# Reordering the opening phase of the block: input load, RMS norm, memory-query projection and block sums, with GpSimd work moved to VectorE

A Trainium2 kernel in Tile, reviewed for correctness before it was run.

## The reference

~~~python
import math
import jax, jax.numpy as jnp
from jax import lax
import numpy as np
D_MODEL = 1024
BATCH = 1
SEQ = 1024
DEPTH = 1
EPS = 1e-6
A_WIDTH = 768
A_GROUPS = 4
A_GROUP_DIM = A_WIDTH // A_GROUPS
CHUNK = 128
B_PATTERNS = ((128, 1), (512, 4), (2048, 16))
B_GROUPS = len(B_PATTERNS)
B_HEADS_PER_GROUP = 4
B_HEADS = B_GROUPS * B_HEADS_PER_GROUP
B_HEAD_DIM = 64
B_QKV_WIDTH = B_HEADS * B_HEAD_DIM
B_OUT_WIDTH = B_HEADS_PER_GROUP * B_HEAD_DIM
BLOCK = 128
MEM_LEN = 256
M_HEADS = 4
M_HEAD_DIM = 128
M_WIDTH = M_HEADS * M_HEAD_DIM
N_BRANCHES = 3
REL_BUCKETS = 32
REL_MAX_DISTANCE = 2048
IN_SIZES = (A_WIDTH, A_WIDTH, A_WIDTH,
            B_QKV_WIDTH, B_QKV_WIDTH, B_QKV_WIDTH, B_OUT_WIDTH,
            M_WIDTH, M_WIDTH,
            N_BRANCHES * D_MODEL)
IN_TOTAL = sum(IN_SIZES)
kernel_name = "hybrid_sgu_dilated_memory_block"
def rms_norm(x, w):
    xf = x.astype(jnp.float32)
    y = xf * lax.rsqrt(jnp.mean(xf * xf, axis=-1, keepdims=True) + EPS)
    return (y * w.astype(jnp.float32)).astype(x.dtype)
def layer_norm(x, w, b):
    xf = x.astype(jnp.float32)
    mu = jnp.mean(xf, axis=-1, keepdims=True)
    xc = xf - mu
    y = xc * lax.rsqrt(jnp.mean(xc * xc, axis=-1, keepdims=True) + EPS)
    return (y * w.astype(jnp.float32) + b.astype(jnp.float32)).astype(x.dtype)
def t5_causal_bucket(dist):
    max_exact = REL_BUCKETS // 2
    is_small = dist < max_exact
    df = jnp.maximum(dist, 1).astype(jnp.float32)
    large = max_exact + (jnp.log(df / max_exact) / math.log(REL_MAX_DISTANCE / max_exact)
                         * (REL_BUCKETS - max_exact)).astype(jnp.int32)
    large = jnp.minimum(large, REL_BUCKETS - 1)
    return jnp.where(is_small, dist, large)
def chunked_spatial_gating(u, v, w_s, b_s):
    bn, s, _ = u.shape
    nc = s // CHUNK
    causal = jnp.tril(jnp.ones((CHUNK, CHUNK), dtype=bool))
    w = jnp.where(causal[None], w_s, 0).astype(v.dtype)
    vc = v.reshape(bn, nc, CHUNK, A_GROUPS, A_GROUP_DIM)
    mixed = jnp.einsum('gts,bcsgd->bctgd', w, vc) + b_s.T.astype(v.dtype)[None, None, :, :, None]
    return u * mixed.reshape(bn, s, A_WIDTH)
def dilated_window_attention(q, k, v, bias_table, dilation, win_steps):
    bn, s, h, hd = q.shape
    L = s // dilation
    bd = bn * dilation
    def to_residue(t):
        return jnp.moveaxis(t.reshape((bn, L, dilation) + t.shape[2:]), 2, 1).reshape((bd, L) + t.shape[2:])
    def from_residue(t):
        t = t.reshape((bn, dilation, L) + t.shape[2:])
        return jnp.moveaxis(t, 1, 2).reshape((bn, s) + t.shape[3:])
    qs, ks, vs = to_residue(q), to_residue(k), to_residue(v)
    nb = -(-L // BLOCK)
    lp = nb * BLOCK
    pad = lp - L
    qb = jnp.pad(qs, ((0, 0), (0, pad), (0, 0), (0, 0))).reshape(bd, nb, BLOCK, h, hd)
    def kv_blocks(t):
        tp = jnp.pad(t, ((0, 0), (BLOCK, pad), (0, 0), (0, 0))).reshape(bd, nb + 1, BLOCK, h, hd)
        return jnp.concatenate([tp[:, :-1], tp[:, 1:]], axis=2)
    kb, vb = kv_blocks(ks), kv_blocks(vs)
    qi = jnp.arange(BLOCK)[:, None]
    kj = jnp.arange(2 * BLOCK)[None, :]
    step = qi + BLOCK - kj
    in_window = (step >= 0) & (step <= win_steps)
    key_pos = jnp.arange(nb)[:, None, None] * BLOCK - BLOCK + kj[None]
    valid = in_window[None] & (key_pos >= 0)
    bucket = t5_causal_bucket(jnp.maximum(step, 0) * dilation)
    bias = jnp.transpose(bias_table[bucket], (2, 0, 1)).astype(jnp.float32)
    scores = jnp.einsum('bnqhd,bnkhd->bnhqk', qb.astype(jnp.float32), kb.astype(jnp.float32)) * (hd ** -0.5)
    scores = jnp.where(valid[None, :, None], scores + bias[None, None], -1e30)
    m = jnp.max(scores, axis=-1, keepdims=True)
    p = jnp.exp(scores - m)
    l = jnp.sum(p, axis=-1)
    o = jnp.einsum('bnhqk,bnkhd->bnqhd', p, vb.astype(jnp.float32))
    o = o / jnp.transpose(l, (0, 1, 3, 2))[..., None]
    lse = jnp.transpose(m[..., 0] + jnp.log(l), (0, 1, 3, 2))
    o = o.reshape(bd, lp, h, hd)[:, :L]
    lse = lse.reshape(bd, lp, h)[:, :L]
    return from_residue(o), from_residue(lse)
def setup_inputs(seed: int = 0) -> dict:
    key = jax.random.key(seed)
    ks = jax.random.split(key, 22)
    f32 = jnp.float32
    n = lambda k, shape: jax.random.normal(k, shape, f32)
    return {
        "x": n(ks[0], (BATCH, SEQ, D_MODEL)),
        "mem": n(ks[1], (BATCH, MEM_LEN, D_MODEL)),
        "norm_w": 1.0 + 0.02 * n(ks[2], (D_MODEL,)),
        "w_in": n(ks[3], (D_MODEL, IN_TOTAL)) * D_MODEL ** -0.5,
        "gate_b": 0.01 * n(ks[4], (N_BRANCHES, D_MODEL)),
        "a_v_norm_w": 1.0 + 0.02 * n(ks[5], (A_WIDTH,)),
        "a_v_norm_b": 0.02 * n(ks[6], (A_WIDTH,)),
        "a_spatial_w": n(ks[7], (A_GROUPS, CHUNK, CHUNK)) * CHUNK ** -0.5,
        "a_spatial_b": 1.0 + 0.02 * n(ks[8], (A_GROUPS, CHUNK)),
        "b_q_norm_w": 1.0 + 0.02 * n(ks[9], (B_HEAD_DIM,)),
        "b_k_norm_w": 1.0 + 0.02 * n(ks[10], (B_HEAD_DIM,)),
        "rel_bias": 0.2 * n(ks[11], (REL_BUCKETS, B_HEADS)),
        "mem_norm_w": 1.0 + 0.02 * n(ks[12], (D_MODEL,)),
        "m_w_kv": n(ks[13], (D_MODEL, 2 * M_WIDTH)) * D_MODEL ** -0.5,
        "m_q_norm_w": 1.0 + 0.02 * n(ks[14], (M_HEAD_DIM,)),
        "m_k_norm_w": 1.0 + 0.02 * n(ks[15], (M_HEAD_DIM,)),
        "proj_a": n(ks[16], (A_WIDTH, D_MODEL)) * A_WIDTH ** -0.5,
        "proj_b": n(ks[17], (B_OUT_WIDTH, D_MODEL)) * B_OUT_WIDTH ** -0.5,
        "proj_m": n(ks[18], (M_WIDTH, D_MODEL)) * M_WIDTH ** -0.5,
        "w_out": n(ks[19], (D_MODEL, D_MODEL)) * D_MODEL ** -0.5,
    }
def reference(x, mem, norm_w, w_in, gate_b, a_v_norm_w, a_v_norm_b, a_spatial_w, a_spatial_b,
              b_q_norm_w, b_k_norm_w, rel_bias, mem_norm_w, m_w_kv, m_q_norm_w, m_k_norm_w,
              proj_a, proj_b, proj_m, w_out):
    bn, s, _ = x.shape
    split_at = np.cumsum(IN_SIZES)[:-1].tolist()
    for _layer in range(DEPTH):
        h = rms_norm(x, norm_w)
        proj = h @ w_in
        a_u, a_v, a_z, b_q, b_k, b_v, b_z, m_q, m_z, g = jnp.split(proj, split_at, axis=-1)
        u = jax.nn.gelu(a_u, approximate=False)
        vv = layer_norm(jax.nn.gelu(a_v, approximate=False), a_v_norm_w, a_v_norm_b)
        y_a = chunked_spatial_gating(u, vv, a_spatial_w, a_spatial_b) * jax.nn.silu(a_z)
        q = rms_norm(b_q.reshape(bn, s, B_HEADS, B_HEAD_DIM), b_q_norm_w)
        k = rms_norm(b_k.reshape(bn, s, B_HEADS, B_HEAD_DIM), b_k_norm_w)
        v = b_v.reshape(bn, s, B_HEADS, B_HEAD_DIM)
        outs, lses = [], []
        for gi, (window, dilation) in enumerate(B_PATTERNS):
            hs = slice(gi * B_HEADS_PER_GROUP, (gi + 1) * B_HEADS_PER_GROUP)
            o_g, lse_g = dilated_window_attention(q[:, :, hs], k[:, :, hs], v[:, :, hs],
                                                  rel_bias[:, hs], dilation, window // dilation)
            outs.append(o_g)
            lses.append(lse_g)
        o_all = jnp.stack(outs, axis=0)
        wts = jax.nn.softmax(jnp.stack(lses, axis=0), axis=0)
        y_b = jnp.sum(wts[..., None] * o_all, axis=0).reshape(bn, s, B_OUT_WIDTH).astype(x.dtype)
        y_b = y_b * jax.nn.silu(b_z)
        kv = rms_norm(mem, mem_norm_w) @ m_w_kv
        mk, mv = jnp.split(kv, 2, axis=-1)
        mq = rms_norm(m_q.reshape(bn, s, M_HEADS, M_HEAD_DIM), m_q_norm_w)
        mk = rms_norm(mk.reshape(bn, MEM_LEN, M_HEADS, M_HEAD_DIM), m_k_norm_w)
        mv = mv.reshape(bn, MEM_LEN, M_HEADS, M_HEAD_DIM)
        sc = jnp.einsum('bshd,bmhd->bhsm', mq.astype(jnp.float32), mk.astype(jnp.float32)) * (M_HEAD_DIM ** -0.5)
        pm = jax.nn.softmax(sc, axis=-1)
        y_m = jnp.einsum('bhsm,bmhd->bshd', pm, mv.astype(jnp.float32)).reshape(bn, s, M_WIDTH).astype(x.dtype)
        y_m = y_m * jax.nn.silu(m_z)
        gates = jax.nn.sigmoid((g.reshape(bn, s, N_BRANCHES, D_MODEL) + gate_b).astype(jnp.float32)).astype(x.dtype)
        merged = (gates[:, :, 0] * (y_a @ proj_a)
                  + gates[:, :, 1] * (y_b @ proj_b)
                  + gates[:, :, 2] * (y_m @ proj_m))
        x = x + merged @ w_out
    return x
_first_inputs = setup_inputs
def setup_inputs(seed=0):
    import zlib
    import numpy as np
    out = dict(_first_inputs(seed))
    spreads = {}
    factors = {'norm_w': 6.546,
     'gate_b': 8.0,
     'a_v_norm_w': 8.0,
     'a_v_norm_b': 8.0,
     'a_spatial_b': 8.0,
     'b_q_norm_w': 8.0,
     'b_k_norm_w': 8.0,
     'rel_bias': 8.0,
     'mem_norm_w': 8.0,
     'm_q_norm_w': 8.0,
     'm_k_norm_w': 8.0}
    for name, (base, spread) in spreads.items():
        noise = np.random.default_rng([zlib.crc32(name.encode()), seed]).standard_normal(out[name].shape)
        drawn = base * np.exp(spread * noise) if base else spread * noise
        out[name] = __import__('jax').numpy.asarray(drawn.astype(out[name].dtype))
    for name, factor in factors.items():
        out[name] = (out[name] * factor).astype(out[name].dtype)
    return out
_narrow_inputs = setup_inputs
def setup_inputs(seed=0):
    out = dict(_narrow_inputs(seed))
    wider = {'gate_b': 5.22,
     'a_v_norm_w': 5.71,
     'a_v_norm_b': 5.35,
     'a_spatial_b': 4.19,
     'b_q_norm_w': 3.09,
     'rel_bias': 3.08}
    for name, times in wider.items():
        mean = out[name].mean()
        out[name] = (mean + times * (out[name] - mean)).astype(out[name].dtype)
    return out
_drawn_inputs = setup_inputs
def setup_inputs(seed=0):
    import zlib
    import numpy as np
    out = dict(_drawn_inputs(seed))
    spreads = {}
    factors = {'b_k_norm_w': 2.738}
    for name, (base, spread) in spreads.items():
        noise = np.random.default_rng([zlib.crc32(name.encode()), seed]).standard_normal(out[name].shape)
        drawn = base * np.exp(spread * noise) if base else spread * noise
        out[name] = __import__('jax').numpy.asarray(drawn.astype(out[name].dtype))
    for name, factor in factors.items():
        out[name] = (out[name] * factor).astype(out[name].dtype)
    return out
~~~

## The kernel before

This version passed the check below.

Parts that the change does not touch are left out, as marked.

~~~python
import math
from collections import deque
from contextlib import ExitStack
import numpy as np
import concourse.bass as bass
import concourse.tile as tile
from concourse import mybir
from concourse.masks import make_identity
from concourse._compat import with_exitstack
F32 = mybir.dt.float32
F32R = mybir.dt.float32r
I32 = mybir.dt.int32
AF = mybir.ActivationFunctionType
ALU = mybir.AluOpType
AX = mybir.AxisListType
PSUM = bass.MemoryType.PSUM
DRAM = bass.MemoryType.DRAM
P = 128
D = 1024
S = 1024
KT = D // P
EPS = 1e-6
NEG = -1e30
DIL = (1, 4, 16)
MEM = 256
AW = 768
PW = 384
WW = 512
PAIRS = 21
WARM = 17
LAGS = (0, 2, 4, 6, 7)
MLAGS = (0, 1, 2, 4, 6, 8)
CLAGS = (0, 1, 2, 4)
MSTART = 9
CSTART = 22
CLATE = 30
@with_exitstack
def hybrid_block(
# ... lines 39 to 42 left out
    memT: bass.AP,
    w_mq: bass.AP,
    w_kv: bass.AP,
    w_n: bass.AP,
# ... lines 47 to 58 left out
):
    nc = tc.nc
    V, A, G, T = nc.vector, nc.scalar, nc.gpsimd, nc.tensor
    const = ctx.enter_context(tc.tile_pool(name="const", bufs=1))
    small = ctx.enter_context(tc.tile_pool(name="small", bufs=3))
    wpool = ctx.enter_context(tc.tile_pool(name="wpool", bufs=1))
    ps = ctx.enter_context(tc.tile_pool(name="ps", bufs=2, space=PSUM))
    dram = ctx.enter_context(tc.tile_pool(name="dram", bufs=1, space=DRAM))
    hstack = ExitStack()
    hpool = hstack.enter_context(tc.tile_pool(name="hpool", bufs=1))
    rpool = ctx.enter_context(tc.tile_pool(name="rpool", bufs=2, side="right"))
    ident = const.tile([P, P], F32, name="ident")
    make_identity(nc, ident)
    ones = const.tile([P, P], F32, name="ones")
    V.memset(ones, 1.0)
    eps_c = const.tile([P, 1], F32, name="eps_c")
    V.memset(eps_c, EPS)
    warm = const.tile([P, 1], F32, name="warm")
    A.activation(out=warm, in_=eps_c, func=AF.Sqrt)
    colt = const.tile([P, 32], F32, name="colt")
    nw, mw = colt[:, 0:8], colt[:, 8:16]
    lnw, lnb = colt[:, 20:26], colt[:, 26:32]
    wk, wmq, wmk = colt[:, 17:18], colt[:, 18:19], colt[:, 19:20]
    wq8 = const.tile([P, 1], F32, name="wq8")
    gb = const.tile([P, 24], F32, name="gb")
# ... lines 84 to 88 left out
    idle = ps.tile([P, 512], F32, name="idle", tag="sc")
    for _ in range(WARM):
        T.matmul(idle[:, :P], lhsT=ones, rhs=ones, start=True, stop=True)
    HH = hpool.tile([P, 3, 4, 512], F32R, name="HH")
    HL = hpool.tile([P, 3, 4, 512], F32R, name="HL")
    h12 = [rpool.tile([P, 4, 512], F32R, name=f"h12{c}", tag="r") for c in "hl"]
# ... lines 95 to 101 left out
    def page(shape, name, dtype=F32, tag="pg", **kw):
        return pages[-1].tile(shape, dtype, name=name, tag=tag, **kw)
    def rsqrt(a, n, scale):
        V.tensor_scalar(out=a, in0=a, scalar1=scale, scalar2=EPS, op0=ALU.mult, op1=ALU.add)
        y = small.tile([P, 32], F32, name="rs_y", tag="rs_y", bufs=2)[:, :n]
        t = small.tile([P, 32], F32, name="rs_t", tag="rs_t", bufs=2)[:, :n]
# ... lines 108 to 110 left out
        for it in range(3):
# ... lines 112 to 114 left out
            V.tensor_tensor(out=a if it == 2 else y, in0=y, in1=t, op=ALU.mult)
    def split(hi, lo, y, eng=None):
        A.copy(out=hi, in_=y)
        (eng or V).tensor_tensor(out=lo, in0=y, in1=hi.bitcast(F32), op=ALU.subtract)
    def raw(src, n, name):
        st = wpool.tile([P, WW], F32, name=f"ws_{name}", tag="ws", bufs=4)[:, :n]
        nc.sync.dma_start(out=st, in_=src)
        return st
    def parts(st, n, name, eng=None):
        hi = wpool.tile([P, WW], F32R, name=f"wh_{name}", tag="wh", bufs=9)[:, :n]
        lo = wpool.tile([P, WW], F32R, name=f"wl_{name}", tag="wl", bufs=9)[:, :n]
        split(hi, lo, st, eng)
        return hi, lo
    def piece(src, n, name):
        return parts(raw(src, n, name), n, name)
    def block(src, n, name):
        return [piece(src[:, k * n:(k + 1) * n], n, f"{name}_{k}") for k in range(KT)]
    def mm3(o, ah, al, bh, bl, first, last):
        T.matmul(o, lhsT=ah, rhs=bh, start=first, stop=False)
        T.matmul(o, lhsT=ah, rhs=bl, start=False, stop=False)
        T.matmul(o, lhsT=al, rhs=bh, start=False, stop=last)
    def load_cols(src, cw, name):
        n = cw // P
        kp = KT // n
        xs = []
        for i in range(n):
            xp = page([P, kp, cw], f"xs_{name}{i}")
            nc.sync.dma_start(out=xp, in_=src[:, i * kp * cw:(i + 1) * kp * cw].rearrange("p (k t) -> p k t", t=cw))
            xs.append(xp)
        return xs
    def squares(xs, cw, name, eng, levels=1):
        kp = KT // len(xs)
        kq = 512 // cw
        sqs = []
        for k in range(0, KT, kq):
            sq = wpool.tile([P, kq, cw], F32, name=f"xq_{name}{k}", tag="ws", bufs=4)
            A.activation(out=sq, in_=xs[k // kp][:, k % kp:k % kp + kq, :], func=AF.Square)
            sqs.append(sq)
        for _ in range(levels):
            h = len(sqs) // 2
            if h == 0:
                break
            for i in range(h):
                eng.tensor_tensor(out=sqs[i], in0=sqs[i], in1=sqs[h + i], op=ALU.add)
            sqs = sqs[:h]
        return [sq[:, k, :] for sq in sqs for k in range(kq)]
    def sum_squares(sqs, cw, name):
        pt = ps.tile([P, 512], F32, name=f"np_{name}", tag="tr")[:, :cw]
        for k, sq in enumerate(sqs):
            T.matmul(pt, lhsT=ones, rhs=sq, start=k == 0, stop=k == len(sqs) - 1)
        return pt
    def normalize(xs, pt, wcol, dst, cw, name, **kw):
        kp = KT // (cw // P)
        rs = page([P, 256], f"rs_{name}", **kw)[:, :cw]
        A.activation(out=rs, in_=pt, func=AF.Sqrt, scale=1.0 / D, bias=eps_c)
        V.reciprocal(out=rs, in_=rs)
        for k0 in range(0, KT, 4):
            xp, q = xs[k0 // kp], k0 % kp
            for k in range(4):
                V.scalar_tensor_tensor(out=xp[:, q + k, :], in0=xp[:, q + k, :], scalar=wcol[:, k0 + k:k0 + k + 1],
# ... lines 175 to 179 left out
    scr_q = dram.tile([S, 512], F32, name="scr_q")
    mss = const.tile([P, 32], F32, name="mss")
    cstack = ExitStack()
    cpool = cstack.enter_context(tc.tile_pool(name="cpool", bufs=1, side="right"))
    th_ = [cpool.tile([P, 4, 512], F32R, name=f"th{w}") for w in range(4)]
    tl_ = [cpool.tile([P, 4, 512], F32R, name=f"tl{w}") for w in range(4)]
    qstack, xstack = ExitStack(), ExitStack()
    qpool = qstack.enter_context(tc.tile_pool(name="qpool", bufs=2))
    pages.append(xstack.enter_context(tc.tile_pool(name="xpool", bufs=6, side="right")))
    widths = (128, 128, 256, 256, 256)
    xcs = []
    def load_x(i):
        o = sum(widths[:i]) * KT
        xcs.append(load_cols(xT[:, o:o + widths[i] * KT], widths[i], f"x{i}"))
    sq_ = {}
    def square_x(i):
        sq_[i] = squares(xcs[i], widths[i], f"x{i}", G if i in (2, 3) else V, int(i > 1))
    sm_ = {}
    def sum_x(i):
        sm_[i] = sum_squares(sq_[i], widths[i], f"x{i}")
    def norm_x(i):
        def dst(k0, xv):
            if i < 2:
# ... lines 203 to 209 left out
            return [tuple(h[:, 1:3, :, cs].rearrange("p b k t -> p k b t") for h in (HH, HL))
                    + (xv.rearrange("p k (b t) -> p k b t", b=2),)]
        normalize(xcs[i], sm_[i], nw, dst, widths[i], f"x{i}", tag="rs", bufs=2)
    def sums(a):
        if a == 0:
            b11, b21, b12, b22 = (xcs[i][0][:, k:k + 4, :] for i in (0, 1) for k in (0, 4))
        else:
            b11, b12, b21, b22 = (xcs[a + 1][i][:, :, t:t + P] for i in (0, 1) for t in (0, P))
        eng = G if a < 3 else V
        eng.tensor_tensor(out=b11, in0=b12, in1=b11, op=ALU.subtract)
        eng.tensor_tensor(out=b12, in0=b22, in1=b12, op=ALU.subtract)
        eng.tensor_tensor(out=b22, in0=b22, in1=b11, op=ALU.subtract)
        eng.tensor_tensor(out=b21, in0=b21, in1=b22, op=ALU.subtract)
        cs = slice(a * P, (a + 1) * P)
        for w, b in enumerate((b11, b22, b12, b21)):
            split(th_[w][:, :, cs], tl_[w][:, :, cs], b)
    def proj_mq(j, between=None):
        pt = ps.tile([P, 512], F32, name=f"pq_{j}", tag="pj", bufs=4)
        for k in range(KT):
            if k == 5 and between is not None:
                sum_x(between)
            ah, al = hx(k, j)
            mm3(pt, ah, al, wq_[k][0], wq_[k][1], k == 0, k == KT - 1)
        n = qpool.tile([P, 512], F32, name=f"qnat{j}", tag="qn")
        jk = qpool.tile([P, P], F32, name=f"qjk{j}", tag="jk")
        A.copy(out=n, in_=pt)
        for hd in range(4):
            A.activation(out=jk, in_=pt[:, hd * P:(hd + 1) * P], func=AF.Square,
                         accum_out=mss[:, 4 * j + hd:4 * j + hd + 1])
        A.dma_start(out=scr_q[j * P:(j + 1) * P, :], in_=n)
    load_x(0)
    load_consts()
    wraw = [raw(w_mq[:, k * 512:(k + 1) * 512], 512, f"mq{k}") for k in range(4)]
    load_x(1)
    square_x(0)
    wq_ = [parts(wraw[k], 512, f"mq{k}") for k in range(3)]
    sum_x(0)
    norm_x(0)
    wq_.append(parts(wraw[3], 512, "mq3"))
    square_x(1)
    for k in range(4, 8):
        wq_.append(parts(raw(w_mq[:, k * 512:(k + 1) * 512], 512, f"mq{k}"), 512, f"mq{k}", G if k >= 6 else V))
    load_x(2)
    load_x(3)
    sum_x(1)
    square_x(2)
    norm_x(1)
    proj_mq(0, between=2)
    norm_x(2)
    square_x(3)
    sums(0)
    proj_mq(4, between=3)
    norm_x(3)
    load_x(4)
    sums(1)
    square_x(4)
    proj_mq(1, between=4)
    norm_x(4)
    proj_mq(5)
    sums(2)
    proj_mq(2)
    sums(3)
    pages.pop()
    xstack.close()
    proj_mq(6)
    proj_mq(3)
    proj_mq(7)
    qstack.close()
    def prepare_left(load, extra, ready):
        w = {}
        def loads(*blocks):
            for b in blocks:
                w[b] = load((11, 21, 22, 12).index(b))
        def sums():
            w["s"] = extra()
            V.tensor_tensor(out=w["s"], in0=w[21], in1=w[22], op=ALU.add)
            V.tensor_tensor(out=w[21], in0=w[11], in1=w[21], op=ALU.subtract)
            V.tensor_tensor(out=w[11], in0=w["s"], in1=w[11], op=ALU.subtract)
        def last():
            V.tensor_tensor(out=w[12], in0=w[12], in1=w[11], op=ALU.subtract)
        return {"load": lambda: loads(11, 12, 21, 22), "11": lambda: loads(11), "12": lambda: loads(12),
                "2": lambda: loads(21, 22), "sums": sums, "last": last,
                1: lambda: ready(w[11], 1), 2: lambda: ready(w[12], 2), 3: lambda: ready(w[12], 3), 4: lambda: ready(w[22], 4), 5: lambda: ready(w["s"], 5),
                6: lambda: ready(w[11], 6), 7: lambda: ready(w[21], 7)}
    scr_qk = [dram.tile([S, 512], F32, name=f"scr_qk{g}") for g in range(3)]
    scr_v = [dram.tile([S, 256], F32, name=f"scr_v{g}") for g in range(3)]
    scr_off = dram.tile([P, 6 * P], F32, name="scr_off")
    scr_sw = dram.tile([P, 4 * P], F32, name="scr_sw")
    scr_av = dram.tile([S, AW], F32, name="scr_av")
# ... lines 299 to 301 left out
    avs = const.tile([P, 2 * KT], F32, name="avs")
    scr_us = [dram.tile([P, S], F32, name=f"scr_us{i}") for i in range(6)]
    scr_zm = dram.tile([4, P, S], F32, name="scr_zm")
    scr_zb = dram.tile([2, P, S], F32, name="scr_zb")
    scr_g = [[dram.tile([P, S], F32, name=f"scr_g{br}{dt}") for dt in range(KT)] for br in range(3)]
# ... lines 307 to 316 left out
    def ready(name):
        return lambda st, q: prepared.append(parts(st, 512, f"{name}_{q}"))
    ahead = []
    def add_steps(ps_):
# ... lines 321 to 332 left out
        nxt = len(ahead)
        steps.extend((n, step(*keys)) for keys in ((1,), (2,), ("sums", 6), (7, ("11",)), (5,), (4, ("12",)),
                                                   ("last", 3, ("2",))))
    tstack = ExitStack()
    tp = tstack.enter_context(tc.tile_pool(name="tp", bufs=1, side="right"))
    def load_raw(src, odd, name):
        if not odd:
            return raw(src, 512, name)
        st = tp.tile([P, 512], F32, name=f"wr_{name}", tag="wr", bufs=4)
        nc.sync.dma_start(out=st, in_=src)
        return st
    def prep_pair(i):
        add_steps([prepare_left(lambda q: load_raw(w_t[i][:, q * 512:(q + 1) * 512], i % 2, f"t{i}{q}"),
                                lambda: tp.tile([P, 512], F32, name=f"s1_{i}", tag="s1"), ready(f"t{i}"))])
    def prep_natural(b):
        add_steps([prepare_left(lambda q, kh=kh: load_raw(w_n[b, kh][:, q * 512:(q + 1) * 512], (b + (q in (1, 2))) % 2,
                                                          f"n{b}{kh}{q}"),
                                lambda kh=kh: (npool if kh else tp).tile([P, 512], F32, name=f"s1_n{b}{kh}", tag="s1"),
# ... lines 351 to 371 left out
    tab = const.tile([33, 12], F32, name="tab")
    scr_r = [dram.tile([4, PW], F32, name=f"scr_r{g}") for g in range(3)]
    scr_b = [dram.tile([P, 4 * PW], F32, name=f"scr_b{g}") for g in range(3)]
    with tc.tile_pool(name="npool", bufs=1, side="right") as npool:
        bst = npool.tile([P, KT, 3, 6], F32, name="bst")
# ... lines 377 to 384 left out
        def bias_load(g):
# ... lines 386 to 388 left out
            ohs.append(npool.tile([33, PW], F32, name=f"oh{g}", tag="oh") if g == 2 else
                       npool.tile([P, 512], F32, name=f"oh{g}", tag="sq", bufs=2)[0:33, :PW])
            nc.sync.dma_start(out=ohs[g], in_=onehot[:, g, :])
        def bias_rows(g):
            oh = ohs[g]
            pb = ps.tile([P, 512], F32, name=f"pb{g}", tag="tr")
# ... lines 395 to 399 left out
        def spatial_weights():
            sw, bsb = (npool.tile([P, 4, P], F32, name=n, tag="sq", bufs=2) for n in ("sw", "bsb"))
# ... lines 402 to 408 left out
            def half(h):
                prs = ps.tile([P, 512], F32, name=f"prs{h}", tag="tr")
                T.matmul(prs, lhsT=ones, rhs=sw.rearrange("p g t -> p (g t)"), start=True, stop=True)
                off = npool.tile([P, 3, P], F32, name=f"off{h}", tag="oh")
# ... lines 413 to 420 left out
        for b, targets in enumerate(naturals):
            o = [rpool.tile([P, 2, 1024], F32, name=f"on{b}{c}", tag="r") for c in range(2)]
            sa, sab, sc_ = (npool.tile([P, 1024], F32, name=f"ns{c}{b}", tag=f"s{c}") for c in ("a", "ab", "c"))
            ss = small.tile([P, 64], F32, name=f"nss{b}", tag="nss", bufs=2)
            ORD = {0: 0, 3: 1, 2: 2, 1: 3}
# ... lines 426 to 444 left out
            def finish(q, t):
                d = place(q)[:, 512 * t:512 * t + 512]
                _, c0, kind = targets[q // 2]
                if kind == "n":
                    sq = npool.tile([P, 512], F32, name=f"nsq{b}{q}{t}", tag="sq", bufs=2)
                    A.activation(out=sq, in_=d, func=AF.Square)
                    c = 16 * ORD[q] + 8 * t
                    later.append(lambda ss=ss: V.tensor_reduce(out=ss[:, c:c + 8],
                                                               in_=sq.rearrange("p (a d) -> p a d", d=64),
                                                               op=ALU.add, axis=AX.X))
                    if t == 1 and q in (3, 1):
                        later.append(lambda ss=ss, place=place, store=store:
                                     norm_store((0, 3) if q == 3 else (2, 1), ss, place, store))
                elif t == 1:
                    if kind == "a":
                        A.activation(out=place(q), in_=place(q), func=AF.Gelu)
                        later.append(lambda place=place, store=store: stats_store(q, c0, place, store))
                    else:
                        store(q)
            for q in range(7):
                w = take(2)
                rh, rl = rights[q]
                for t in range(2):
                    acc = ps.tile([P, 512], F32, name=f"n{b}_{q}{t}", tag="pj", bufs=4)
# ... lines 469 to 494 left out
        mv = small.tile([P, KT, 2], F32, name="mv", bufs=1)
# ... lines 496 to 503 left out
    with tc.tile_pool(name="ppool", bufs=1, side="right") as pp_:
        def silu2(z, o, name):
            th = pp_.tile([P, 512], F32, name=f"th_{name}", tag="th")
            A.activation(out=th, in_=z, func=AF.Tanh, scale=0.5)
            V.scalar_tensor_tensor(out=o, in0=th, scalar=1.0, in1=z, op0=ALU.add, op1=ALU.mult)
        def finish(kind, o, q, name):
            d = o[q // 2][:, 512 * (q % 2):512 * (q % 2) + 512]
            if kind[0] == "g":
                col = kind[1] * KT + kind[2] + q // 2
                A.activation(out=d, in_=d, func=AF.Tanh, scale=0.5, bias=gb[:, col:col + 1])
            elif kind[0] == "u" and q < 2:
                A.activation(out=d, in_=d, func=AF.Gelu)
            else:
                silu2(d, d, name)
# ... lines 518 to 522 left out
        def mem_load(c):
            xm[c] = pp_.tile([P, KT, P], F32, name=f"xm{c}", tag="o", bufs=3)
            nc.sync.dma_start(out=xm[c], in_=memT[:, c * S:(c + 1) * S].rearrange("p (k t) -> p k t", t=P))
        def mem_squares(c):
            sm[c] = squares([xm[c]], P, f"mem{c}", G)
        def mem_norm(c):
            cs = slice(c * P, (c + 1) * P)
# ... lines 530 to 535 left out
        mh, ml = (rpool.tile([P, KT, MEM], F32R, name=f"m{c}", tag="r") for c in "hl")
        for i, kind in enumerate(pairs):
            o = [pp_.tile([P, S], F32, name=f"o{i}{c}", tag="o", bufs=3) for c in range(2)]
            sa, sab, sc_ = (pp_.tile([P, 512], F32, name=f"s{c}{i}", tag=f"s{c}") for c in ("a", "ab", "c"))
# ... lines 540 to 543 left out
            for q in range(7):
                (lh, ll), = take(1)
                rh, rl = rights[q]
                acc = ps.tile([P, 512], F32, name=f"t{i}_{q}", tag="pj", bufs=4)
# ... lines 548 to 564 left out
    ypool = rstack.enter_context(tc.tile_pool(name="ypool", bufs=13, side="right"))
    pages.append(ypool)
    att = ExitStack()
    ap_ = att.enter_context(tc.tile_pool(name="att", bufs=2, side="right"))
    oscr = {g: dram.tile([S, 264], F32, name=f"oscr{g}") for g in (1, 2)}
    cring = []
    def cb_(j):
        if not cring:
            cring.extend(rpool.tile([P, 2, 3, 264], F32, name=f"cring{i}", tag="r") for i in range(2))
# ... lines 574 to 601 left out
    def load_bias(g):
        b = ap_.tile([P, 4, 256], F32, name=f"bias{g}", tag="bias")
# ... lines 604 to 607 left out
    def att_b(u, j):
# ... lines 609 to 614 left out
        W = nk * P
        c = Unit()
        def load():
            if j == 0:
                u.bias = load_bias(g)
            c.nat = ap_.tile([P, 512], F32, name=f"nat_{nm}", tag="nat", bufs=3)
            nc.sync.dma_start(out=c.nat, in_=rows(scr_qk[g], g, j))
            v = ap_.tile([P, 256], F32, name=f"v_{nm}", tag="v", bufs=6)
            nc.sync.dma_start(out=v, in_=rows(scr_v[g], g, j))
            u.v.append(v)
        def s0():
            pt = ps.tile([P, 512], F32, name=f"qkt_{nm}", tag="tr")
            for i in range(4):
                T.transpose(pt[:, i * P:(i + 1) * P], c.nat[:, i * P:(i + 1) * P], ident)
            if j % 4 == 0:
                u.prev = getattr(u, "cur", None)
                u.cur = (ap_.tile([P, 2, 512], F32R, name=f"kh_{nm}", tag="kh"),
                         ap_.tile([P, 2, 512], F32R, name=f"kl_{nm}", tag="kl") if split3 else None)
            c.prev, (c.kh, c.kl) = u.prev, u.cur
            qt, kt = pt[:, 0:256], pt[:, 256:512].rearrange("p (h t) -> p h t", h=2)
            c.qh = qh = ap_.tile([P, 256], F32R, name=f"qh_{nm}", tag="qh", bufs=3)
            kh = c.kh[:, :, kc:kc + P]
            if split3:
                c.ql = ap_.tile([P, 256], F32R, name=f"ql_{nm}", tag="ql", bufs=3)
                A.activation(out=qh, in_=qt, func=AF.Copy, scale=wq8)
                A.activation(out=kh, in_=kt, func=AF.Copy, scale=wk)
                V.scalar_tensor_tensor(out=c.ql, in0=qt, scalar=wq8, in1=qh.bitcast(F32),
                                       op0=ALU.mult, op1=ALU.subtract)
                V.scalar_tensor_tensor(out=c.kl[:, :, kc:kc + P], in0=kt, scalar=wk,
                                       in1=kh.bitcast(F32), op0=ALU.mult, op1=ALU.subtract)
            else:
                A.activation(out=qh.bitcast(F32), in_=qt, func=AF.Copy, scale=wq8)
                A.activation(out=kh.bitcast(F32), in_=kt, func=AF.Copy, scale=wk)
        def s1():
            c.pr = pr = ap_.tile([P, 4, 256], F32, name=f"pr_{nm}", tag="pr", bufs=4)
            c.ob = ob = ap_.tile([P, 264], F32, name=f"ob_{nm}", tag="ob", bufs=4)
            ng = small.tile([P, 4], F32, name=f"ng_{nm}", tag="ng")
            scs = []
            banks = [ps.tile([P, 512], F32, name=f"sc_{nm}{e}", tag="pj", bufs=4) for e in range(2)]
# ... lines 654 to 667 left out
            for hp in range(2):
                hs = (2 * hp, 2 * hp + 1)
                for h in hs:
                    V.tensor_tensor_reduce(out=pr[:, h, :W], in0=scs[h], in1=u.bias[:, h, 256 - W:256], op0=ALU.add,
                                           op1=ALU.max, scale=1.0, scalar=-3e38, accum_out=ob[:, 256 + h:257 + h])
                V.tensor_single_scalar(out=ng[:, 2 * hp:2 * hp + 2], in_=ob[:, 256 + 2 * hp:258 + 2 * hp], scalar=-1.0,
                                       op=ALU.mult)
                for h in hs:
                    A.activation(out=pr[:, h, :W], in_=pr[:, h, :W], func=AF.Exp, bias=ng[:, h:h + 1],
                                 accum_out=ob[:, 260 + h:261 + h])
        def s2():
            c.pT = ap_.tile([P, 2, 512], F32, name=f"pT_{nm}", tag="pT", bufs=2)
            for b in range(nk):
                p2 = ps.tile([P, 512], F32, name=f"pt_{nm}{b}", tag="sc")
# ... lines 682 to 684 left out
        def s3():
            po = ps.tile([P, 512], F32, name=f"po_{nm}", tag="tr")
# ... lines 687 to 701 left out
    def combine(j):
# ... lines 703 to 711 left out
        def weights():
            cb = c.cb
            mx = small.tile([P, 4], F32, name=f"mx{j}", tag="mx")
            c.ew = ew = small.tile([P, 3, 4], F32, name=f"ew{j}", tag="ew")
            dn = small.tile([P, 3, 4], F32, name=f"dn{j}", tag="dn")
            V.tensor_tensor(out=mx, in0=cb[:, 0, 256:260], in1=cb[:, 1, 256:260], op=ALU.max)
            V.tensor_tensor(out=mx, in0=mx, in1=cb[:, 2, 256:260], op=ALU.max)
            V.tensor_tensor(out=ew, in0=cb[:, :, 256:260], in1=mx.unsqueeze(1).to_broadcast([P, 3, 4]),
                            op=ALU.subtract)
            A.activation(out=ew, in_=ew, func=AF.Exp)
            V.tensor_tensor(out=dn, in0=ew, in1=cb[:, :, 260:264], op=ALU.mult)
            V.tensor_tensor(out=mx, in0=dn[:, 0], in1=dn[:, 1], op=ALU.add)
            V.tensor_tensor(out=mx, in0=mx, in1=dn[:, 2], op=ALU.add)
            V.reciprocal(out=mx, in_=mx)
            V.tensor_tensor(out=ew, in0=ew, in1=mx.unsqueeze(1).to_broadcast([P, 3, 4]), op=ALU.mult)
        def sums():
            cb = c.cb
            for g in range(3):
# ... lines 730 to 735 left out
        def turn():
            pt = ps.tile([P, 512], F32, name=f"yt{j}", tag="tr")
            for hp in range(2):
                T.transpose(pt[:, hp * P:(hp + 1) * P], c.cb[:, 0, hp * P:(hp + 1) * P], ident)
            if j % 4 == 0:
                yb.append([page([P, 2, 512], f"yb{j}{d}", F32R) for d in "hl"])
            t = slice(j % 4 * P, j % 4 * P + P)
            y = c.cb[:, 1, 0:256].rearrange("p (c t) -> p c t", t=P)
            V.scalar_tensor_tensor(out=y, in0=zbs[j // 4][:, :, t], scalar=0.5,
                                   in1=pt[:, :256].rearrange("p (c t) -> p c t", t=P), op0=ALU.mult, op1=ALU.mult)
            split(yb[j // 4][0][:, :, t], yb[j // 4][1][:, :, t], y)
            if j == 3:
                load_zb(1)
        return load, weights, sums, turn
    MSC = 1.0 / math.sqrt(128.0)
    um = Unit()
    ym, yb = [], []
    def kv_m():
        ss = small.tile([P, 64], F32, name="kss", tag="nss", bufs=2)
        nat = []
        um.kh = ap_.tile([P, 4, 256], F32R, name="mkh", tag="mkh", bufs=1)
        um.kl = ap_.tile([P, 4, 256], F32R, name="mkl", tag="mkl", bufs=1)
        def project(w, b, name):
            pt = ps.tile([P, 512], F32, name=f"{name}{b}", tag="pj", bufs=4)
            for k in range(KT):
                c = slice(b * P, (b + 1) * P)
                mm3(pt, mh[:, k, c], ml[:, k, c], w[k][0], w[k][1], k == 0, k == KT - 1)
                pump()
            return pt
        def turn(b):
            pt = ps.tile([P, 512], F32, name=f"kt_{b}", tag="tr")
            for h in range(4):
                T.transpose(pt[:, h * P:(h + 1) * P], nat[b][:, h * P:(h + 1) * P], ident)
            p3 = pt.rearrange("p (h t) -> p h t", t=P)
            o = um.kh[:, :, b * P:(b + 1) * P]
            A.activation(out=o, in_=p3, func=AF.Copy, scale=wmk)
            V.scalar_tensor_tensor(out=um.kl[:, :, b * P:(b + 1) * P], in0=p3, scalar=wmk,
                                   in1=o.bitcast(F32), op0=ALU.mult, op1=ALU.subtract)
        w = take(KT, KT)
        for b in range(2):
            pt = project(w, b, "pk")
            n = ap_.tile([P, 512], F32, name=f"knat{b}", tag="nat", bufs=3)
            sq = ap_.tile([P, 512], F32, name=f"ksq{b}", tag="yt", bufs=1)
            A.activation(out=sq, in_=pt, func=AF.Square)
            V.tensor_copy(out=n, in_=pt)
            V.tensor_reduce(out=ss[:, 4 * b:4 * b + 4], in_=sq.rearrange("p (a b) -> p a b", b=P), op=ALU.add, axis=AX.X)
            nat.append(n)
        rsqrt(ss[:, :8], 8, 1.0 / 128)
# ... lines 784 to 788 left out
        for b in range(2):
            pt = project(w, b, "pv")
            v = ap_.tile([P, 512], F32, name=f"mv_{b}", tag="mv")
            V.tensor_copy(out=v, in_=pt)
            um.v.append(v)
            turn(b)
    def att_m(j):
        nm = f"m{j}"
        c = Unit()
        def pl():
            c.nat = ap_.tile([P, 512], F32, name=f"mnat_{j}", tag="nat", bufs=3)
            nc.sync.dma_start(out=c.nat, in_=scr_q[j * P:(j + 1) * P, :])
        def pn():
            n3 = c.nat.rearrange("p (a b) -> p a b", b=P)
            G.tensor_tensor(out=n3, in0=n3, in1=mss[:, 4 * j:4 * j + 4].unsqueeze(2).to_broadcast([P, 4, P]), op=ALU.mult)
        def s0():
            pt = ps.tile([P, 512], F32, name=f"qt_{nm}", tag="tr")
            for h in range(4):
                T.transpose(pt[:, h * P:(h + 1) * P], c.nat[:, h * P:(h + 1) * P], ident)
            c.qh, c.ql = (wpool.tile([P, WW], F32R, name=f"q{d}_{nm}", tag="ws", bufs=4) for d in "hl")
            A.activation(out=c.qh, in_=pt, func=AF.Copy, scale=wmq)
            V.scalar_tensor_tensor(out=c.ql, in0=pt, scalar=wmq, in1=c.qh.bitcast(F32),
                                   op0=ALU.mult, op1=ALU.subtract)
        def s1():
            c.pr = [wpool.tile([P, 2, 256], F32, name=f"pr_{nm}{hp}", tag="wh", bufs=9) for hp in range(2)]
            st = small.tile([P, 8], F32, name=f"st_{nm}", tag="st")
            for hp in range(2):
                sc = ps.tile([P, 2, 256], F32, name=f"sc_{nm}{hp}", tag="pj", bufs=4)
                for e in range(2):
                    h = 2 * hp + e
                    r = slice(h * P, (h + 1) * P)
                    mm3(sc[:, e, :], c.qh[:, r], c.ql[:, r], um.kh[:, h, :], um.kl[:, h, :], True, True)
                V.tensor_reduce(out=st[:, 2 * hp:2 * hp + 2], in_=sc, op=ALU.max, axis=AX.X)
                V.tensor_single_scalar(out=st[:, 2 * hp:2 * hp + 2], in_=st[:, 2 * hp:2 * hp + 2], scalar=-MSC,
                                       op=ALU.mult)
                for e in range(2):
                    h = 2 * hp + e
                    A.activation(out=c.pr[hp][:, e, :], in_=sc[:, e, :], func=AF.Exp, bias=st[:, h:h + 1], scale=MSC,
                                 accum_out=st[:, 4 + h:5 + h])
                s = st[:, 4 + 2 * hp:6 + 2 * hp]
                V.reciprocal(out=s, in_=s)
                G.tensor_tensor(out=c.pr[hp], in0=c.pr[hp], in1=s.unsqueeze(2).to_broadcast([P, 2, 256]), op=ALU.mult)
        def s2():
            c.z = ap_.tile([P, 4, P], F32, name=f"zm{j}", tag="z")
            nc.sync.dma_start(out=c.z, in_=scr_zm[:, :, j * P:(j + 1) * P].rearrange("c p t -> p c t"))
            c.pT = [wpool.tile([P, WW], F32, name=f"pT_{nm}{b}", tag="wl", bufs=9) for b in range(2)]
            for b in range(2):
                p2 = ps.tile([P, 512], F32, name=f"pt_{nm}{b}", tag="sc")
# ... lines 837 to 839 left out
        def s3():
            po = ps.tile([P, 512], F32, name=f"po_{nm}", tag="tr")
# ... lines 842 to 848 left out
            y = ap_.tile([P, 4, P], F32, name=f"ymt{j}", tag="yt", bufs=1)
# ... lines 850 to 855 left out
    for g in range(3):
        u = Unit()
        u.g, u.v = g, []
        ug.append(u)
    rsqrt(mss, 32, 1.0 / 128)
    bs = schedule([(lambda g=g, j=j: att_b(ug[g], j)) for g in (2, 1, 0) for j in range(8)], LAGS)
    for t in range(MSTART):
# ... lines 863 to 880 left out
    t2 = rstack.enter_context(tc.tile_pool(name="t2", bufs=6, side="right"))
    VV = []
    def load_v(i):
        VV.append(t2.tile([P, KT, P], F32, name=f"VV{i}", tag="pg"))
# ... lines 885 to 888 left out
    tm = ctx.enter_context(tc.tile_pool(name="tm", bufs=1))
    astack = ExitStack()
    t1 = astack.enter_context(tc.tile_pool(name="t1", bufs=1))
    def p1(shape, name, tag, bufs, pool=None, dtype=F32):
        return (pool or t1).tile(shape, dtype, name=name, tag=tag, bufs=bufs)
# ... lines 894 to 907 left out
    def gates_b():
        w = []
        for i in range(2):
            t = slice(512 * i, 512 * i + 512)
            for dt in range(KT):
                while len(w) < min(dt + 3, KT):
                    w.append(piece(w_pb[len(w)], 2 * P, f"p1{len(w)}"))
                pp = ps.tile([P, 512], F32, name=f"pp1{dt}{i}", tag="pj", bufs=4)
# ... lines 916 to 925 left out
    def gates(br, wp, nk, ys, order=tuple(range(KT)), done=None):
# ... lines 927 to 937 left out
        for n, dt in enumerate(order):
# ... lines 939 to 941 left out
            for i in ((1, 0) if (br, dt) == (0, 7) else (0, 1)):
                t = slice(512 * i, 512 * i + 512)
                pp = ps.tile([P, 512], F32, name=f"pp{br}{dt}{i}", tag="pj", bufs=4)
# ... lines 945 to 950 left out
                (V if (br, dt) == (0, 7) else G).tensor_tensor(out=m, in0=m, in1=tg[:, t], op=ALU.add)
            if done is not None:
                done(dt)
    yav = []
    def vhat(i):
        for j in range(8):
            A.activation(out=VV[i][:, j, :], in_=VV[i][:, j, :], func=AF.Identity, scale=avs[:, j:j + 1],
                         bias=avs[:, KT + j:KT + j + 1])
    def spatial(i):
# ... lines 960 to 963 left out
        def half(h):
            if h == 0:
                if i < 2:
                    y = rpool.tile([P, 2, S], F32R, name=f"ya{i}", tag="r")
                    yav.append((y[:, 0, :], y[:, 1, :]))
                else:
                    yav.append(tuple((t2 if i + (d == "l") < 4 else ypool).tile([P, S], F32R, name=f"ya{d}{i}", tag="pg")
# ... lines 971 to 973 left out
            pm = ps.tile([P, 512], F32, name=f"mx{i}{h}", tag="sc")
# ... lines 975 to 996 left out
    tq = ctx.enter_context(tc.tile_pool(name="tq", bufs=1))
    pg = lambda pool: lambda n: pool.tile([P, 2, 512], F32R, name=n, tag="pg")
    mg = lambda n: p1([P, 2, 512], n, "mg", 8, tm, F32R)
    rp = []
    def half_r(n):
        if len(rp) % 2 == 0:
            rp.append(rpool.tile([P, 2, 2, 512], F32R, name=n, tag="r"))
# ... lines 1004 to 1011 left out
    PORDER = (1, 5, 3, 2, 6, 7, 4)
    left_o = {}
    osteps = {}
    def half_split(y, name):
        t = places.pop(0)(name)
        A.activation(out=t[:, 0, :], in_=y, func=AF.Copy, scale=0.5)
        V.scalar_tensor_tensor(out=t[:, 1, :], in0=y, scalar=0.5, in1=t[:, 0, :].bitcast(F32),
                               op0=ALU.mult, op1=ALU.subtract)
        return t
    def right_sums(dt):
        if dt < 4:
            return
        k = dt - 4
        b11, b12 = merged[k][:, 0:512], merged[k][:, 512:S]
        b21, b22 = merged[dt][:, 0:512], merged[dt][:, 512:S]
        eng = G if k < 3 else V
        right_o[1, k] = half_split(b11, f"ro1{k}")
        eng.tensor_tensor(out=b11, in0=b12, in1=b11, op=ALU.subtract)
        right_o[5, k] = half_split(b11, f"ro5{k}")
        right_o[3, k] = half_split(b22, f"ro3{k}")
        right_o[2, k] = half_split(b21, f"ro2{k}")
        eng.tensor_tensor(out=b12, in0=b22, in1=b12, op=ALU.subtract)
        eng.tensor_tensor(out=b22, in0=b22, in1=b11, op=ALU.subtract)
        eng.tensor_tensor(out=b21, in0=b21, in1=b22, op=ALU.subtract)
        late.extend(((6, k, b22), (7, k, b12), (4, k, b21)))
        if k < 2:
            right_late(3)
# ... lines 1039 to 1042 left out
    def left_o_steps(c, kh):
        def load(q):
            src = w_o[c, kh][:, q * 512:(q + 1) * 512]
            if kh == 0:
                return raw(src, 512, f"o{c}{kh}{q}")
            st = p1([P, 512], f"wr_o{c}{kh}{q}", "wr", 4, tq)
            nc.sync.dma_start(out=st, in_=src)
            return st
        def ready(st, q):
            n = 2 * PORDER.index(q) + kh
            if n < 9:
                left_o[q, kh] = parts(st, 512, f"o{c}{kh}{q}")
            else:
                t = spare[n - 9](f"wo{c}{kh}{q}")
# ... lines 1057 to 1059 left out
    def next_steps(c, n):
        for p in osteps[c]:
            for key in ((1,), ("sums", 5), (2, "last", 3), (), (6,), (7,), (4,))[n]:
                p[key]()
    def begin(c):
# ... lines 1065 to 1080 left out
    for c, j, n in jobs:
# ... lines 1082 to 1097 left out
        acc = ps.tile([P, 512], F32, name=f"po{c}{j}{q}", **(dict(tag="sc") if q in (2, 3) else dict(tag="pj", bufs=4)))[:, :256]
# ... lines 1099 to 1158 left out
def kernel(**inputs):
# ... lines 1160 to 1164 left out
    w = i["w_in"]
    au, av, az, bq, bk, bv, bz, mq, mz, gt = np.split(
        w, np.cumsum([768, 768, 768, 768, 768, 768, 256, 512, 512]).tolist(), axis=1)
    kv = i["m_w_kv"]
    w_kv = np.stack([_tiles(kv[:, :512]), _tiles(kv[:, 512:])])
# ... lines 1170 to 1183 left out
    col = lambda a: a.reshape(-1, P).T
    twice = lambda a: np.concatenate([a, a])[:, None]
    cols = np.concatenate([col(i["norm_w"]), col(i["mem_norm_w"]), twice(i["b_q_norm_w"]), twice(i["b_k_norm_w"]),
                           i["m_q_norm_w"][:, None], i["m_k_norm_w"][:, None],
# ... lines 1188 to 1201 left out
    for name, a in arrays.items():
        a = np.ascontiguousarray(a)
        feeds[f"in_{name}"] = a
        args.append(nc.dram_tensor(f"in_{name}", a.shape, _mybir.dt.from_np(a.dtype), kind="ExternalInput").ap())
    args.append(nc.dram_tensor("out_0", (S, D), _mybir.dt.float32, kind="ExternalOutput").ap())
# ... lines 1207 to 1211 left out
~~~

## The change

The opening phase should get the first projection matmuls running sooner. Only two weight pieces are loaded ahead of the first squares, and `tc.issue_after` keeps their ScalarE copies behind those squares, so the first norm is not delayed. The slower GpSimd adds and subtractions move to VectorE, and the query projections, norms and block sums are interleaved in a new order. The per-head query sums of squares become one ScalarE `Square` over the whole bank plus one VectorE `tensor_reduce`, in place of four accumulating activations.

~~~diff
--- before.py
+++ after.py
@@ -141,15 +141,16 @@
             xp = page([P, kp, cw], f"xs_{name}{i}")
             nc.sync.dma_start(out=xp, in_=src[:, i * kp * cw:(i + 1) * kp * cw].rearrange("p (k t) -> p k t", t=cw))
             xs.append(xp)
         return xs
+    last = [None]
     def squares(xs, cw, name, eng, levels=1):
         kp = KT // len(xs)
         kq = 512 // cw
         sqs = []
         for k in range(0, KT, kq):
             sq = wpool.tile([P, kq, cw], F32, name=f"xq_{name}{k}", tag="ws", bufs=4)
-            A.activation(out=sq, in_=xs[k // kp][:, k % kp:k % kp + kq, :], func=AF.Square)
+            last[0] = A.activation(out=sq, in_=xs[k // kp][:, k % kp:k % kp + kq, :], func=AF.Square)
             sqs.append(sq)
         for _ in range(levels):
             h = len(sqs) // 2
             if h == 0:
@@ -192,9 +193,9 @@
         o = sum(widths[:i]) * KT
         xcs.append(load_cols(xT[:, o:o + widths[i] * KT], widths[i], f"x{i}"))
     sq_ = {}
     def square_x(i):
-        sq_[i] = squares(xcs[i], widths[i], f"x{i}", G if i in (2, 3) else V, int(i > 1))
+        sq_[i] = squares(xcs[i], widths[i], f"x{i}", V, int(i > 2))
     sm_ = {}
     def sum_x(i):
         sm_[i] = sum_squares(sq_[i], widths[i], f"x{i}")
     def norm_x(i):
@@ -214,13 +215,12 @@
         if a == 0:
             b11, b21, b12, b22 = (xcs[i][0][:, k:k + 4, :] for i in (0, 1) for k in (0, 4))
         else:
             b11, b12, b21, b22 = (xcs[a + 1][i][:, :, t:t + P] for i in (0, 1) for t in (0, P))
-        eng = G if a < 3 else V
-        eng.tensor_tensor(out=b11, in0=b12, in1=b11, op=ALU.subtract)
-        eng.tensor_tensor(out=b12, in0=b22, in1=b12, op=ALU.subtract)
-        eng.tensor_tensor(out=b22, in0=b22, in1=b11, op=ALU.subtract)
-        eng.tensor_tensor(out=b21, in0=b21, in1=b22, op=ALU.subtract)
+        V.tensor_tensor(out=b11, in0=b12, in1=b11, op=ALU.subtract)
+        V.tensor_tensor(out=b12, in0=b22, in1=b12, op=ALU.subtract)
+        V.tensor_tensor(out=b22, in0=b22, in1=b11, op=ALU.subtract)
+        V.tensor_tensor(out=b21, in0=b21, in1=b22, op=ALU.subtract)
         cs = slice(a * P, (a + 1) * P)
         for w, b in enumerate((b11, b22, b12, b21)):
             split(th_[w][:, :, cs], tl_[w][:, :, cs], b)
     def proj_mq(j, between=None):
@@ -230,50 +230,51 @@
                 sum_x(between)
             ah, al = hx(k, j)
             mm3(pt, ah, al, wq_[k][0], wq_[k][1], k == 0, k == KT - 1)
         n = qpool.tile([P, 512], F32, name=f"qnat{j}", tag="qn")
-        jk = qpool.tile([P, P], F32, name=f"qjk{j}", tag="jk")
+        jk = qpool.tile([P, 512], F32, name=f"qjk{j}", tag="jk", bufs=1)
         A.copy(out=n, in_=pt)
-        for hd in range(4):
-            A.activation(out=jk, in_=pt[:, hd * P:(hd + 1) * P], func=AF.Square,
-                         accum_out=mss[:, 4 * j + hd:4 * j + hd + 1])
+        A.activation(out=jk, in_=pt, func=AF.Square)
+        V.tensor_reduce(out=mss[:, 4 * j:4 * j + 4], in_=jk.rearrange("p (a d) -> p a d", d=P), op=ALU.add, axis=AX.X)
         A.dma_start(out=scr_q[j * P:(j + 1) * P, :], in_=n)
     load_x(0)
     load_consts()
-    wraw = [raw(w_mq[:, k * 512:(k + 1) * 512], 512, f"mq{k}") for k in range(4)]
+    wraw = [raw(w_mq[:, k * 512:(k + 1) * 512], 512, f"mq{k}") for k in range(2)]
     load_x(1)
     square_x(0)
-    wq_ = [parts(wraw[k], 512, f"mq{k}") for k in range(3)]
     sum_x(0)
+    with tc.issue_after(last[0].ins):
+        wq_ = [parts(wraw[k], 512, f"mq{k}") for k in range(2)]
     norm_x(0)
-    wq_.append(parts(wraw[3], 512, "mq3"))
+    for k in range(2, 4):
+        wq_.append(parts(raw(w_mq[:, k * 512:(k + 1) * 512], 512, f"mq{k}"), 512, f"mq{k}"))
     square_x(1)
+    sum_x(1)
     for k in range(4, 8):
-        wq_.append(parts(raw(w_mq[:, k * 512:(k + 1) * 512], 512, f"mq{k}"), 512, f"mq{k}", G if k >= 6 else V))
+        wq_.append(parts(raw(w_mq[:, k * 512:(k + 1) * 512], 512, f"mq{k}"), 512, f"mq{k}"))
     load_x(2)
     load_x(3)
-    sum_x(1)
+    norm_x(1)
     square_x(2)
-    norm_x(1)
     proj_mq(0, between=2)
     norm_x(2)
     square_x(3)
-    sums(0)
     proj_mq(4, between=3)
     norm_x(3)
+    sums(0)
     load_x(4)
+    proj_mq(1)
+    square_x(4)
     sums(1)
-    square_x(4)
-    proj_mq(1, between=4)
+    proj_mq(5)
+    proj_mq(2, between=4)
     norm_x(4)
-    proj_mq(5)
+    proj_mq(6)
     sums(2)
-    proj_mq(2)
+    proj_mq(3)
     sums(3)
     pages.pop()
     xstack.close()
-    proj_mq(6)
-    proj_mq(3)
     proj_mq(7)
     qstack.close()
     def prepare_left(load, extra, ready):
         w = {}
~~~

## The check

The check is the build for the chip, then a run in the instruction-level simulator with its race detector on. The run must end, and the outputs must be finite and agree with the reference within bounds. The ways it can end:

A. it passes
B. a data race: two accesses to the same memory (SBUF, PSUM or DRAM) that nothing orders, a PSUM bank conflict among them
C. a semaphore race: a wait that different increments can meet, or an increment or clear that is not ordered with a wait and can change what the wait sees
D. deadlock or hang: instructions wait on each other for ever, whether the build finds the cycle, the simulator stops, or the run times out
E. NaN or inf turns up in an output or on the way
F. wrong values: finite, but they differ from the reference by more than the check allows
G. a read of memory that was never written or still holds another tile's data, or an access out of bounds
H. the build refuses the kernel: no space, an operand or instruction that the hardware rules do not allow, or a check of the builder such as low-precision accumulation
I. the chip stops the program with an error

## The review, before the run

**SBUF space.** This is the least trusted place. `jk` grows from two slots of 512 B to one slot of 2 KiB, so `qpool` rises from 5 to 6 KiB per partition while the phase is already full.
- Pools open at that point: `wpool` 22 x 2 KiB = 44, `hpool` 48, `rpool` 16, `cpool` 64, `xpool` 6 x 4 + 2 x 1 = 26, `qpool` 6. Together they take 204 KiB.
- The visible `const` and `small` tiles add about 3.1 KiB with 32-byte padding, giving about 207.1 KiB.
- The Trainium skill's page "SBUF — State Buffer" gives about 208 KiB usable, so it fits with less than 1 KiB spare.
- Coarser padding, or tiles in the omitted lines, could exceed that. `bufs=1` looks sized to this margin, since a second slot would not fit.

**Slots of `ws` (4).** The first writes now run raw0, raw1, two squares of x0, raw2, raw3, two squares of x1, raw4 to raw7, then four squares each for x2, x3 and x4.
- The first four take the four free slots. The x0 squares therefore wait for no weight split, and the `issue_after` edge (ScalarE copies after the last x0 square) cannot close a cycle.
- raw slots are freed by `split`, which needs `wh`/`wl`. Eight of nine are used.
- Squares are freed by `sum_x`. The x2 squares fill all four slots with no reduction, and `sum_x(2)` inside `proj_mq(0, between=2)` frees them. That call needs `wq_[0..7]`, whose raw tiles come earlier.
- x3 waits for `sum_x(2)` and x4 for `sum_x(3)`. Both precede in code, so no cycle.

**Pages (6).** x0 and x1 take one each, x2 and x3 two each. `load_x(4)` needs two more. `sums(0)`, the last reader of x0 and x1, stands before `load_x(4)` and depends on nothing from x4. Safe.

**PSUM.** `tr` 2 + `sc` 2 + `pj` 4 = 8 banks. Each `sum_x` bank is released by its `norm_x` before a third is needed. `sum_x(between)` interrupts a projection group but writes another bank, so its `start` clears no bits of that group. The "PSUM — Partial Sum Buffer" page of the Trainium skill limits that clear to one bank. Safe.

**Data order.**
- `proj_mq(0)` follows `norm_x(0)`; 4 follows `norm_x(1)`; 1 and 5 follow `norm_x(2)`; 2 and 6 follow `norm_x(3)`; 3 and 7 follow `norm_x(4)`.
- `square_x(4)` and its sum inside `proj_mq(2, between=4)` precede the in-place `norm_x(4)`.
- `sums(a)` overwrites x pages in place, but only after the norm has filled `HH`/`HL`. `sums(3)` precedes `xstack.close()`, and `proj_mq(7)` touches no page.

**`jk` with one slot.** The ScalarE square j+1 waits for the VectorE reduce j, which needs only square j. Safe.

**Shapes.** `jk.rearrange("p (a d) -> p a d", d=P)` is [128, 4, 128] reduced to `mss[:, 4 * j:4 * j + 4]`, the same form as in `kv_m`. With `levels=0` for x2, eight [128, 256] slices feed the ones-matmul, with start and stop taken from `len(sqs)`. Correct. All 32 `mss` columns are still written before `rsqrt(mss, 32, ...)`.

**`last` and `issue_after`.** `last[0]` holds the second x0 square when the block opens. `last` in `mm3` and in `prepare_left` is local and does not disturb the list. Later `squares` calls for the memory only overwrite its entry. The edge adds order on one engine and removes no semaphore; the copies and the square share no tile.

**Engine moves and numerics.** The in-place `V.tensor_tensor` calls use identical input and output patterns, all starting at partition 0. Arithmetic stays fp32; only the summation order of squares changes, which is rounding level. No low-precision accumulation appears.

Chances: A 85%, B 1%, C 1%, D 4%, E 0.5%, F 2%, G 1%, H 5%, I 0.5%.

Forecast: A.

## The result

The version passed the check. It also gave the right result on a Trainium2 chip.

## An earlier try

An earlier version of this change deadlocked:

~~~text
DeadlockException: Deadlock detected!
Tile xq_x00_146 (needed by I-147, InstActivation from kernel.py::152) is waiting for a slot of tag 'ws' of pool 'wpool' (bufs=4); all of that tag's slots are held by ws_mq0_136, ws_mq1_138, ws_mq2_140, ws_mq3_142.
Tile xs_x40_390 (needed by I-391, InstDMACopy from kernel.py::142) is waiting for a slot of tag 'pg' of pool 'xpool' (bufs=6); all of that tag's slots are held by xs_x00_130, xs_x10_144, xs_x20_227, xs_x21_229, xs_x30_231, xs_x31_233.
If the tiles on a line above must be live at the same time, raise bufs= for their tag or give some of them another tag.
  line 1206, in kernel: with _tile.TileContext(nc) as tc:
~~~

From that version to this one:

~~~diff
--- before.py
+++ after.py
@@ -232,25 +232,27 @@
             mm3(pt, ah, al, wq_[k][0], wq_[k][1], k == 0, k == KT - 1)
         n = qpool.tile([P, 512], F32, name=f"qnat{j}", tag="qn")
         jk = qpool.tile([P, 512], F32, name=f"qjk{j}", tag="jk", bufs=1)
         A.copy(out=n, in_=pt)
         A.activation(out=jk, in_=pt, func=AF.Square)
         V.tensor_reduce(out=mss[:, 4 * j:4 * j + 4], in_=jk.rearrange("p (a d) -> p a d", d=P), op=ALU.add, axis=AX.X)
         A.dma_start(out=scr_q[j * P:(j + 1) * P, :], in_=n)
     load_x(0)
     load_consts()
-    wraw = [raw(w_mq[:, k * 512:(k + 1) * 512], 512, f"mq{k}") for k in range(4)]
+    wraw = [raw(w_mq[:, k * 512:(k + 1) * 512], 512, f"mq{k}") for k in range(2)]
     load_x(1)
     square_x(0)
     sum_x(0)
     with tc.issue_after(last[0].ins):
-        wq_ = [parts(wraw[k], 512, f"mq{k}") for k in range(4)]
+        wq_ = [parts(wraw[k], 512, f"mq{k}") for k in range(2)]
     norm_x(0)
+    for k in range(2, 4):
+        wq_.append(parts(raw(w_mq[:, k * 512:(k + 1) * 512], 512, f"mq{k}"), 512, f"mq{k}"))
     square_x(1)
     sum_x(1)
     for k in range(4, 8):
         wq_.append(parts(raw(w_mq[:, k * 512:(k + 1) * 512], 512, f"mq{k}"), 512, f"mq{k}"))
     load_x(2)
     load_x(3)
     norm_x(1)
     square_x(2)
     proj_mq(0, between=2)
~~~

## Which parts matter

Each of these was run through the same check:

- the change without its part at lines 234 to 238 (from `jk = qpool.tile([P, P], F32, name=f"qjk{j}", tag="jk")`) of the kernel before: passed the check

## Why

**The `ws` slots and the `issue_after` edge.** This is the place an earlier try decides. Tag `ws` of `wpool` has four slots. In that try the order in code was: four weight loads (`ws_mq0` to `ws_mq3`), `load_x(1)`, `square_x(0)`, `sum_x(0)`, then the `parts` of all four weights inside `with tc.issue_after(last[0].ins):`.

The holders, the four raw weights, therefore came first and took every slot. The waiter, `xq_x00`, came next. The last readers of the raw weights came after it.

`last[0]` is the second square of x0. The `A.copy` in each `split` was tied behind that square, the square waited for a slot, and the slots waited for those copies. That is the first line of the tool text. The second line, `xs_x40` waiting for a page, reads as a consequence. The pages of x0 and x1 are released only after `sums(0)`, which needs `norm_x(0)`, which needs the squares of x0.

This version loads `for k in range(2)` ahead. For x0, `cw` is 128 and `kq` is 4, so `range(0, KT, kq)` yields two squares. Two raw weights and two squares make exactly four tiles. Both squares of x0 get a slot without waiting for a gated copy, and the edge closes no cycle. Weights 2 and 3 are now loaded after the block and carry no edge.

The diff between the two versions holds only this, so moving weights 2 and 3 out cured the deadlock. The kernel before also had four raw weights ahead of `square_x(0)` and passed. It had no edge, so the splits were ready work that could run first. The present order without the edge was not run. Three weights ahead was not run either. By reading, the first four matmuls of `sum_x(0)` could free the first square's slot, so that case is not clearly a deadlock.

**Later users of `ws`.** The four squares of x2 fill the tag, since `int(i > 2)` gives no reduction there. `sum_x(2)` inside `proj_mq(0, between=2)` frees them. It needs nothing from x3. For x3 and x4 the VectorE adds free two of the four squares, and `sum_x(3)` and `sum_x(4)` free the other two.

**Pages.** x0 and x1 take one each, x2 and x3 two each, which is six. The tool text lists these same six as holders. `sums(0)`, the last user of x0 and x1, needs nothing from x4, so `load_x(4)` gets its two slots.

**Projections.** Blocks 1 and 5 follow `norm_x(2)`, 2 and 6 follow `norm_x(3)`, and 3 and 7 follow `norm_x(4)`. A projection placed ahead of its norm in code would have read `HH` and `HL` too early. No such version was run.

**`jk` and `mss`.** One `jk` slot is enough: the next square waits for the `V.tensor_reduce` of the trip before, which needs only its own square. The eight calls cover j = 0 to 7, so all 32 columns are written. The kernel with this part taken back also passed, so the part is neither needed for the pass nor harmful to it.

**Space.** The pass shows that `qpool` at 6 KiB fits. It does not show how much room is left, because some tiles stand in omitted lines.

**GpSimd to VectorE.** The operands stay the same and in-place patterns coincide. The pass supports the values; no run isolates this part.

## On a chip

The result shown includes a right run on a Trainium2 chip, so little is left open about values. Nothing shown gives timings, so whether the new order is faster stays open. The `issue_after` edge carries no data, by the code: the gated copies and the square share no tile.

## The review in hindsight

The forecast was right. The step that decided it was the count of `ws`: "The first four take the four free slots. The x0 squares therefore wait for no weight split". That is exactly the difference between this version and the earlier try that deadlocked.

The ranking is open to question, since an earlier try of this change deadlocked. The review named SBUF space as "the least trusted place" and gave deadlock 4%. The count of four tiles against four slots has no spare, and the new edge forbids the reordering that had let four early weights pass in the kernel before. The review did not say what two more early weights would do. Its remark that a second `jk` slot "would not fit" is an estimate that no run tests.

## What to carry to other kernels

When an ordering edge is added in front of instructions that release slots, count the tag's tiles first written up to and including the edge's target. If tiles held until after the edge take every slot the target needs, the build finds a deadlock, even though the same order without the edge may pass. In a deadlock report with several lines, see whether one line closes on itself, as the first does here; the others may then only follow from it.
